# A change to a kernel

A Trainium2 kernel in raw Bass. Each change is traced through the code before it is run; then its result is given, and at the end why.

## The inputs

From the reference program:

~~~python
D_MODEL = 1024
BATCH = 1
SEQ = 256
DEPTH = 2
DEC_BATCH = 8
DEC_SEQ = 16
PAST_LEN = 256
CHUNK = 64
N_A = DEPTH // 2
N_B = DEPTH - N_A
GMLP_BLOCK = 128
D_GATE = 2 * D_MODEL
N_SG = 8
SG_W = D_GATE // N_SG
N_HEADS = 8
NOPE_DIM = 64
ROPE_DIM = 32
V_DIM = 64
Q_RANK = 384
KV_RANK = 256
ROPE_THETA = 10000.0
Q_BLOCK = 128
SCALE = (NOPE_DIM + ROPE_DIM) ** -0.5
N_EGROUPS = 4
EXPERTS_PER_GROUP = 4
N_EXPERTS = N_EGROUPS * EXPERTS_PER_GROUP
TOP_K = 2
D_EXPERT = 512
EPS = 1e-6
NEG = -1e30
kernel_name = 'yoco_gmlp_mla_hmoe_stream_step'
~~~

The reference program's inputs, by name, type and shape:

~~~text
x_prompt: float32 [1, 256, 1024]
x_sample: float32 [8, 16, 1024]
cache_ckv: float32 [8, 256, 256]
cache_krope: float32 [8, 256, 32]
norm_mix: float32 [2, 1024]
norm_ffn: float32 [2, 1024]
gm_w_in: float32 [1, 1024, 4096]
gm_b_in: float32 [1, 4096]
gm_ln_g: float32 [1, 2048]
gm_ln_b: float32 [1, 2048]
gm_w_s: float32 [1, 8, 128, 128]
gm_b_s: float32 [1, 8, 128]
gm_w_out: float32 [1, 2048, 1024]
gm_b_out: float32 [1, 1024]
kv_norm: float32 [1024]
w_dkv: float32 [1024, 288]
kv_a_norm: float32 [256]
k_rope_norm: float32 [32]
w_uk: float32 [256, 8, 64]
w_uv: float32 [256, 8, 64]
k_nope_norm: float32 [64]
w_dq: float32 [1, 1024, 384]
q_a_norm: float32 [1, 384]
w_uq: float32 [1, 384, 8, 96]
q_nope_norm: float32 [1, 64]
q_rope_norm: float32 [1, 32]
w_o: float32 [1, 512, 1024]
moe_w_group: float32 [2, 1024, 4]
moe_b_group: float32 [2, 4]
moe_w_expert: float32 [2, 1024, 16]
moe_b_expert: float32 [2, 16]
moe_w1: float32 [2, 16, 1024, 512]
moe_w3: float32 [2, 16, 1024, 512]
moe_w2: float32 [2, 16, 512, 1024]
~~~

## The kernel

This version passes the check below. Parts that the changes do not touch are left out, as marked.

~~~python
from contextlib import ExitStack
import numpy as np
import concourse.bass as bass
from concourse import mybir
ALU = mybir.AluOpType
ACT = mybir.ActivationFunctionType
AX = mybir.AxisListType
F32 = mybir.dt.float32
F32R = mybir.dt.float32r
I32 = mybir.dt.int32
U32 = mybir.dt.uint32
P = 128
TILES = 3
SAMPLE = 2
TOK = TILES * P
D = 1024
KD = D // P
# ... lines 18 to 21 left out
SEQ, DECB, DECS, PAST = 256, 8, 16, 256
CHUNK = 64
HEADS, NOPE, ROPE, VD = 8, 64, 32, 64
QK = NOPE + ROPE
QR, KVR = 384, 256
SCALE = QK ** -0.5
NG, EPG = 4, 4
NE = NG * EPG
DE = 512
KE = DE // P
EPS = 1e-6
BIG = 1e30
NEG = -1e30
SLOTS = 2 * TOK
CAP = 72
EXTRA = SLOTS // (CAP + 1)
ROWS = SLOTS + CAP
WCOL = 4096
N_IN, N_OUT = 8, 4
V_STORED, LAT_STORED = 16, 16 + 96
M_MOE = [N_IN + N_OUT, N_IN + N_OUT + 3 * NE]
C_ID, C_UP, C_ONE = 0, 128, 256
# ... lines 44 to 46 left out
C_IOTA = C_RANKW + 16
# ... lines 48 to 54 stand in the diff
    c[:, C_UP:C_UP + P] = np.triu(np.ones((P, P)), 1)
# ... lines 56 to 64 left out
    c[:, C_RANKW:C_RANKW + 16] = 32 - np.arange(16)
    c[:, C_IOTA:C_IOTA + 16] = np.arange(16)
    for x in range(2):
# ... lines 68 to 73 stand in the diff
    top = ExitStack()
    with top:
        def sem(name):
            return top.enter_context(nc.semaphore(name))
        def sb(name, shape, dt=F32, scope=top):
            return scope.enter_context(nc.sbuf_tensor(name, shape, dt))
        xrows = nc.dram_tensor("moe_xrows", (ROWS, D), F32, kind="Internal").ap()
        yrows = nc.dram_tensor("moe_yrows", (ROWS, D), F32, kind="Internal").ap()
        h = sb("h", [P, TILES, D])
        const = sb("const", [P, CONST_W])
        ident, upper, ones = const[:, C_ID:C_ID + P], const[:, C_UP:C_UP + P], const[:, C_ONE:C_ONE + P]
        with ExitStack() as before:
            raw = sb("raw", [P, 3, WCOL], F32, before)
        raw_lo = sb("raw_lo", [P, 3, WCOL], F32R)
        gain = sb("gain", [P, D])
# ... lines 89 to 94 stand in the diff
        dve_step, act_step = sem("dve_step"), sem("act_step")
        steps = {"dve": 0, "act": 0}
        def dve_link(v, ins):
            steps["dve"] += 1
            ins.then_inc(dve_step, 1)
            v.wait_ge(dve_step, steps["dve"])
        def act_link(a, ins):
            steps["act"] += 1
            ins.then_inc(act_step, 1)
            a.wait_ge(act_step, steps["act"])
# ... lines 105 to 128 left out
        def split_product(pe, m, outs, xh, xl, wh, wl, nk, halves, start=True, stop=True):
# ... lines 130 to 169 left out
        ld_const, ld_gain, ld_ws, ld_route = map(sem, ["ld_const", "ld_gain", "ld_ws", "ld_route"])
# ... lines 171 to 173 left out
        gm_xn, gm_xT, gm_xh, gm_xl = map(sem, ["gm_xn", "gm_xT", "gm_xh", "gm_xl"])
# ... lines 175 to 194 left out
        def gm_sync(sp):
# ... lines 196 to 203 left out
            for m in range(1, N_IN + N_OUT):
# ... lines 205 to 207 left out
                dst = raw_in(m % 2) if m < N_IN else raw_out(m % 2)
# ... lines 209 to 254 left out
        def gm_vector(v):
# ... lines 256 to 300 left out
            gate_pairs(v, 6)
# ... lines 302 to 307 stand in the diff
                else:
                    v.wait_ge(w_used, N_IN + N_OUT)
                nc.vector.tensor_tensor(h[:, t].rearrange("p (c n) -> p c n", c=2), h[:, t].rearrange("p (c n) -> p c n", c=2),
# ... lines 311 to 317 stand in the diff
            for p in (p0, p0 + 1):
# ... lines 319 to 328 left out
            for p in (p0, p0 + 1):
                v.wait_ge(uth_ready, p + 1)
                nc.vector.tensor_tensor(utl[:, 2 * p:2 * p + 2], u[:, 2 * p:2 * p + 2], uth[:, 2 * p:2 * p + 2].bitcast(F32),
                                        ALU.subtract).then_inc(utl_ready, 1)
# ... lines 333 to 350 left out
        def gm_scalar(a):
            a.wait_ge(ws_zeroed, 1)
            for t in range(TILES):
                a.wait_ge(ld_h[t], 16)
# ... lines 355 to 360 stand in the diff
            gm_split_h(a, 1)
# ... lines 362 to 410 left out
        def gm_tensor(pe):
# ... lines 412 to 423 left out
            def v_high(m, ks):
                wh, wl = views(m)
# ... lines 426 to 432 left out
            def v_low(m):
                wh, wl = views(m)
# ... lines 435 to 461 left out
            def u_chunks(g):
                m = N_V + g
                wh, wl = views(m)
# ... lines 465 to 512 left out
            def out_high(m, j, t):
                wh, wl = views(m)
# ... lines 515 to 521 left out
            def out_low(m, j, t):
                wh, wl = views(m)
# ... lines 524 to 545 left out
        moe = ExitStack()
        w_hi = [sb(f"moe_wh{i}", [P, WCOL], F32R, moe) for i in range(2)]
# ... lines 548 to 556 left out
        w_lo = [raw_lo[:, 0, :], raw_lo[:, 1, :], raw_lo[:, 2, :], low3[:], low4[:], low5[:]]
# ... lines 558 to 563 left out
        rows = sb("moe_rows", [P, 4, D], F32, moe)
        NT = NG + NE
        logit = sb("rt_logit", [P, TILES, NT], F32, moe)
# ... lines 567 to 585 stand in the diff
        ovt = sb("rt_over_table", [P, 2 * EXTRA + 1], F32, moe)
        ovt_i = sb("rt_over_table_i", [P, 2 * EXTRA + 1], I32, moe)
        moe.close()
        xT_rows = [rows[:, 3], spare[:, 0], rows[:, 3]]
        y_rows = [rows[:, i] for i in range(4)] + [spare[:, i] for i in range(2)]
        BX, BA, BB, BH, BY, BR = 0, 2, 3, 4, 5, 7
# ... lines 592 to 597 stand in the diff
        silu_done, hid_done = sem("silu_done"), sem("hid_done")
        hT_done, hh_ready, hl_ready = sem("hT_done"), sem("hh_ready"), sem("hl_ready")
        y_out, y_stored, y_final = sem("y_out"), sem("y_stored"), sem("y_final")
        y_back, combined = [sem(f"y_back{t}") for t in range(TILES)], sem("combined")
        over = [{k: sem(f"over{l}_{k}") for k in ("w", "x", "pe", "act", "hid", "st")} for l in range(2)]
# ... lines 603 to 608 stand in the diff
        def w_in_expert(l, name, e):
            w = A[name][l, bass.ds(e, 1)]
            return w.rearrange("o (p k) n -> p (o k) n", p=P)
# ... lines 612 to 681 stand in the diff
            with sp.Fori(0, EXTRA) as i:
# ... lines 683 to 688 stand in the diff
                        sp.dma_start(moe_w_view(raw[:, slot, :], KE if slot == 2 else KD),
# ... lines 690 to 696 stand in the diff
                step(e, e % 2, e // 2)
            with eng.Fori(0, (NE - 4) // 2) as i:
# ... lines 699 to 701 left out
        def is_first(e):
            return isinstance(e, int) and e == 0
        def is_last(e):
            return isinstance(e, int) and e == NE - 1
        def moe_pool(g, l):
            if l == 0:
                g.dma_start(xrows[SLOTS:ROWS], A["x_prompt"][0, 0:CAP, :]).then_inc(pad_written, 16)
                g.wait_ge(gm_xn, 2 * TILES)
# ... lines 710 to 712 left out
                g.dma_start(gain[:], A["kv_norm"].rearrange("(a n) -> a n", a=1).partition_broadcast(P)).then_inc(ld_kvg, 16)
# ... lines 714 to 726 stand in the diff
            t_ = tmp[:, :, 0:n]
            w = const[:, C_RANKW:C_RANKW + n].unsqueeze(1).to_broadcast(shape)
            dve_link(v, nc.vector.tensor_reduce(value, x, AX.X, ALU.max))
            dve_link(v, nc.vector.tensor_tensor(t_, x, value.unsqueeze(2).to_broadcast(shape), ALU.is_equal))
            dve_link(v, nc.vector.tensor_tensor(t_, t_, w, ALU.mult))
            dve_link(v, nc.vector.tensor_reduce(key, t_, AX.X, ALU.max))
            dve_link(v, nc.vector.tensor_tensor(out, t_, key.unsqueeze(2).to_broadcast(shape), ALU.is_equal))
# ... lines 734 to 741 left out
        def route_vector(v, l):
            inverse_of_roots(v)
            for t in range(TILES):
# ... lines 745 to 796 stand in the diff
            dve_link(v, nc.vector.tensor_scalar(o[:, 1], c0, 0.0, None, ALU.is_gt))
            for n in range(1, (TOK - 1) // CAP):
# ... lines 799 to 804 left out
            nc.vector.tensor_copy(ovt[0:1, 2 * EXTRA:2 * EXTRA + 1], o[:, 2, NE - 1:NE]).then_inc(dve_step, 1)
# ... lines 806 to 817 left out
        def route_scalar(a, l):
            def square(t):
                a.wait_ge(h_mixed, TILES * l + t + 1)
                act_link(a, nc.scalar.activation(squares_junk[:], h[:, t], ACT.Square, accum_out=stat[:, 0, t:t + 1]))
            def xT_copy(t):
                n = TILES * l + t
                a.wait_ge(rt_xT, n + 1)
                if t == 2:
                    a.wait_ge(rt_logits, n - 1)
# ... lines 827 to 835 stand in the diff
                                 scale=1.0 / D).then_inc(rms_ready, 1)
# ... lines 837 to 839 left out
            a.wait_ge(rt_picked, 2 * l + 2)
            nc.scalar.activation(ex[:], ex[:], ACT.Exp).then_inc(rt_exp, 1)
        def route_tensor(pe, l):
# ... lines 843 to 850 left out
            def logits(t):
# ... lines 852 to 855 left out
                last.then_inc(rt_logits, 1)
# ... lines 857 to 859 left out
            transpose_rows(2)
# ... lines 861 to 879 stand in the diff
            return ps[:, BX:BX + 2, 0:4 * CAP].rearrange("p b (k t) -> p b k t", t=CAP)
        def x_part(x):
            return x[:].rearrange("p (b k) t -> p b k t", b=2)
        def moe_scalar(a, l):
            E0 = NE * l
            def x_high(e, par):
                a.wait_ge(xT_done, E0 + e + 1)
                nc.scalar.activation(x_part(xsplit[par][0]), x_banks(), ACT.Copy).then_inc(xh_ready, 1)
            def hidden_high(e):
                a.wait_ge(hT_done, E0 + e + 1)
                nc.scalar.activation(hth[:], ps[:, BH, 0:KE * CAP].rearrange("p (k t) -> p k t", t=CAP), ACT.Copy
# ... lines 891 to 899 stand in the diff
                at_least(a, hid_done, E0 + e)
                nc.scalar.activation(sil[:], ps[0:CAP, BA], ACT.Silu).then_inc(silu_done, 1)
                if not is_first(e):
                    hidden_high(e - 1)
# ... lines 904 to 909 stand in the diff
                    moe_split_h(a, l, 4, 1, 4, 0)
                else:
# ... lines 912 to 920 stand in the diff
            with a.Fori(0, EXTRA) as i:
                with a.If(n_over > i):
                    a.wait_ge(s["pe"], 4 * i + 1)
                    nc.scalar.activation(rows[:, 1, 0:KD * CAP].rearrange("p (b k t) -> p b k t", b=2, t=CAP), x_banks(),
                                         ACT.Copy).then_inc(s["act"], 1)
# ... lines 926 to 928 left out
                    nc.scalar.activation(rows[:, 3, 0:KE * CAP], ps[:, BH, 0:KE * CAP], ACT.Copy).then_inc(s["act"], 1)
                    a.wait_ge(s["pe"], 4 * i + 4)
                    nc.scalar.activation(rows[0:CAP, 2].rearrange("p (b n) -> p b n", b=2), ps[0:CAP, BY:BY + 2],
                                         ACT.Copy).then_inc(s["act"], 1)
        def moe_vector(v, l):
            E0 = NE * l
            def x_low(e, par):
                v.wait_ge(xh_ready, E0 + e + 1)
                nc.vector.tensor_tensor(x_part(xsplit[par][1]), x_banks(), x_part(xsplit[par][0]).bitcast(F32),
                                        ALU.subtract).then_inc(xl_ready, 1)
            def hidden_low(e):
                v.wait_ge(hh_ready, E0 + e + 1)
# ... lines 941 to 946 stand in the diff
                    hidden_low(e - 1)
                moe_split_l(v, l, *([3, 0, 3] if is_first(e) else [3 * e + 2, 2, 5 if par else 2]))
                v.wait_ge(w_used, M_MOE[l] + (2 if is_first(e) else 3 * e + 1))
                v.wait_ge(silu_done, E0 + e + 1)
# ... lines 951 to 976 left out
# ... lines 977 to 990 stand in the diff
            def transpose_hidden(e):
                pe.wait_ge(hid_done, E0 + e + 1)
                at_least(pe, hl_ready, E0 + e)
                for k in range(KE):
# ... lines 995 to 1007 stand in the diff
                at_least(pe, silu_done, E0 + e)
                product_x(e, par, *([0, 0, 0] if f else [3 * e - 1, 2, 2 if par else 5]), BA).then_inc(w_used, 1)
                if not f:
# ... lines 1011 to 1017 stand in the diff
# ... lines 1018 to 1050 left out
        at = ExitStack()
        KC = 2 * P
# ... lines 1053 to 1056 left out
        krT = sb("at_krT", [QK, DECB + 1, KC], F32, at)
        rinv = sb("at_rinv", [P, DECB, KALL], F32, at)
        qa = sb("at_qa", [P, 2, DECB, HEADS * DECS], F32, at)
        sqT = qa[:].rearrange("p s b n -> p s (b n)")
        pcT = sb("at_pcT", [P, 2, HEADS, DECB, DECS], F32, at)
# ... lines 1062 to 1067 stand in the diff
        rot = raw[:, 2, WCOL - 2 * 24 * 16:].rearrange("p (i n c) -> p i n c", i=2, c=ROPE // 2)
        g_kva, g_kr = sb("at_g_kva", [P, KVR], F32, at), sb("at_g_kr", [P, ROPE], F32, at)
# ... lines 1070 to 1081 left out
        cTn = sb("at_cTn", [P, 2, P], F32, at)
        q_words = q_sb[:].rearrange("p t h n -> p (t h n)")
# ... lines 1084 to 1090 stand in the diff
        p_sb = work[:, 0:2].rearrange("p a n -> p (a n)")
# ... lines 1092 to 1101 left out
        ld_at2 = sem("ld_at2")
# ... lines 1103 to 1110 stand in the diff
        sm_o, pads_zeroed = sem("sm_o"), sem("pads_zeroed")
        at_xn, at_xT, at_xc, at_proj, at_projc = map(sem, ["at_xn", "at_xTd", "at_xc", "at_proj", "at_projc"])
# ... lines 1113 to 1120 left out
        at_y = sem("at_y")
# ... lines 1122 to 1128 left out
        def load_cached(sp, half):
            n = slice(8 * half, 8 * half + 8)
            sp.dma_start(cst[:, n, 0:KVR], A["cache_ckv"].rearrange("b (t p) r -> p (b t) r", p=P)[:, n]
                         ).then_inc(ld_cache[half], 16)
# ... lines 1133 to 1140 stand in the diff
            sp.dma_start(w_dkv, A["w_dkv"].rearrange("(k p) n -> p k n", p=P)).then_inc(ld_at, 16)
# ... lines 1142 to 1170 left out
        def scale_rows(v, x, a, b, st, gain_row=None):
            y = x[:, :, a:b]
            shape = [P, x.shape[1], b - a]
# ... lines 1174 to 1192 left out
        def at_vector(v):
# ... lines 1194 to 1238 left out
            shape = [P, TILES, HEADS, 16]
# ... lines 1240 to 1244 left out
            nc.vector.tensor_scalar(new_rinv[:], ps[:, 7, 0:P], 1.0 / NOPE, EPS, ALU.mult, ALU.add).then_inc(nw_rinv, 1)
# ... lines 1246 to 1257 left out
            nc.vector.tensor_copy(oT[0:VD, :, SEQ:], o3[0:VD, :, 0]).then_inc(at_o, 1)
# ... lines 1259 to 1267 stand in the diff
        def mean_squares(v, half):
            v.wait_ge(ch_ssq, 4 * half + 4)
            nc.vector.tensor_scalar(rinv[:, 4 * half:4 * half + 4, 0:KC], ps[:, 6:8].rearrange("p b (x k) -> p (b x) k", x=2),
                                    1.0 / NOPE, EPS, ALU.mult, ALU.add).then_inc(ch_rms, 1)
# ... lines 1272 to 1340 left out
        def at_scalar(a):
# ... lines 1342 to 1363 left out
            for t in range(TILES):
# ... lines 1365 to 1373 left out
                nc.scalar.activation(c_sb[:, t], ps[:, 4, 0:KVR + ROPE], ACT.Copy).then_inc(at_projc, 1)
                nc.scalar.activation(cq_sb[:, t], ps[:, 5, 0:QR], ACT.Copy).then_inc(at_projc, 1)
# ... lines 1376 to 1380 left out
            for t in range(TILES):
# ... lines 1382 to 1384 left out
                nc.scalar.activation(cqT[:], ps[:, 6, 0:QR].rearrange("p (k t) -> p k t", k=3), ACT.Copy).then_inc(at_cqTc, 1)
                a.wait_ge(at_qd, t + 1)
                nc.scalar.activation(q_sb[:, t].rearrange("p (b h) n -> p b (h n)", b=2), ps[:, 4:6, 0:QR], ACT.Copy
# ... lines 1388 to 1398 stand in the diff
                if t < SAMPLE:
                    nc.scalar.activation(qT[:, t].rearrange("p h n -> p (h n)"), src, ACT.Copy,
# ... lines 1401 to 1405 left out
            a.wait_ge(nw_rinv, 1)
            nc.scalar.activation(new_rinv[:], new_rinv[:], ACT.Sqrt).then_inc(sq_ready, 1)
# ... lines 1408 to 1465 left out
        def at_tensor(pe):
# ... lines 1467 to 1473 left out
            def turn_cache(b):
                if b:
                    pe.wait_ge(ch_c, 2 * b)
                for i in range(2):
                    row = cst[:, 2 * b + i]
# ... lines 1479 to 1552 left out
            pe.wait_ge(at_qc, TILES)
# ... lines 1554 to 1568 stand in the diff
            pe.wait_ge(at_qn, 1)
# ... lines 1570 to 1642 left out
            pe.wait_ge(sm_pcc, DECB)
# ... lines 1644 to 1651 left out
            for t in range(TILES):
                for c in range(2):
# ... lines 1654 to 1660 stand in the diff
                for k in range(2):
                    last = nc.tensor.transpose(ps[:, 0, k * P:(k + 1) * P], c_sb[:, n, k * P:(k + 1) * P], ident)
# ... lines 1663 to 1734 left out
def kernel(**inputs):
# ... lines 1736 to 1741 left out
    for name in _INS:
        a = _np.ascontiguousarray(inputs[name])
        arrays[f"in_{name}_dram"] = a
        ins[name] = nc.dram_tensor(f"in_{name}_dram", a.shape, _mybir.dt.from_np(a.dtype), kind="ExternalInput").ap()
    arrays["in_const_dram"] = constants()
    ins["const"] = nc.dram_tensor("in_const_dram", (P, CONST_W), _mybir.dt.float32, kind="ExternalInput").ap()
    for i, (shape, dtype) in enumerate(_OUTS):
# ... lines 1749 to 1753 left out
~~~

## The check

Each version is built for the chip and then run in the instruction-level simulator with its race detector on. The run must end, and the outputs must be finite and agree with the reference within bounds. A version can fail by a data race, a semaphore race, a deadlock, NaN or inf, wrong values, a read of memory that it has not written, or a refusal by the build. The simulator fills memory that was never written with NaN and refuses most reads of bytes that still belong to an earlier tile. The race detector takes semaphore waits and drains, with what follows from them, as order. Queue order serves between TensorE's matmuls and transposes, except in the row-tile case below; on another engine it does not order a compute instruction's write after an earlier compute instruction's read, whatever the distance. It also counts as data races, when nothing orders them, two engines on one PSUM bank and 32-partition quadrant, reads included; two matmuls from different row tiles of one tiling mode into one bank and quadrant; and two Pool instructions in which different Q7 cores both read or both write the same 16 partitions, the cores being counted from each operand's start partition. A wait on an engine's compute instruction covers its earlier compute instructions. Most reads of SBUF or PSUM bytes last written under another tensor's name are refused, padding included.

## Change 1, to the kernel above

~~~diff
--- before.py
+++ after.py
@@ -48,7 +48,8 @@
 C_HEADS = C_IOTA + 16
 C_OWN = C_HEADS + 224
 C_EPS = C_OWN + 240
-CONST_W = C_EPS + 1
+C_SLOT = C_EPS + 1
+CONST_W = C_SLOT + CAP
 def constants():
     c = np.zeros((P, CONST_W), np.float32)
     c[:, C_ID:C_ID + P] = np.eye(P)
@@ -68,6 +69,7 @@
         c[NOPE * x:NOPE * (x + 1), C_HEADS + 96 + DECS * x:C_HEADS + 96 + DECS * (x + 1)] = 1.0
     c[:, C_OWN:C_EPS] = NEG
     c[:, C_EPS] = EPS
+    c[:, C_SLOT:C_SLOT + CAP] = np.arange(1, CAP + 1)
     c[:, C_OWN + P - DECS:C_OWN + P] = 0.0
     return c
 def build(nc, A, O):
@@ -89,6 +91,7 @@
         stat = sb("stat", [P, 2, 4])
         wroute = sb("wroute", [P, 2, KD, NG + NE])
         broute = sb("broute", [P, 2, NG + NE])
+        sums = sb("rt_sums", [P, 2 * P], F32R)
         ps = top.enter_context(nc.psum_tensor("ps", [P, 8, 512], F32))
         raw_loaded = [sem(f"raw_loaded{i}") for i in range(6)]
         wh_ready, wl_ready, w_used = sem("wh_ready"), sem("wl_ready"), sem("w_used")
@@ -302,6 +305,7 @@
             for m in range(N_IN + 1, N_IN + N_OUT):
                 gm_split_l(v, m)
             moe_split_l(v, 0, 0, 0, 0)
+            nc.vector.memset(picked[:, TILES].bitcast(F32), 0.0).then_inc(gm_xn, 1)
             for t in range(TILES):
                 if t < TILES - 1:
                     v.wait_ge(part_done, 12 + t + 1)
@@ -311,7 +315,7 @@
                                         ps[:, 2 * t:2 * t + 2], ALU.add).then_inc(h_mixed, 1)
                 weigh_rows(v, 0, t)
         def gm_xl_part(v, t):
-            v.wait_ge(gm_xh, t + 1)
+            v.wait_ge(gm_xh, t + 2)
             nc.vector.tensor_tensor(xtl[:, :, t * P:(t + 1) * P], ps[:, 2 * t:2 * t + 2].rearrange("p b (k t) -> p (b k) t", t=P),
                                     xth[:, :, t * P:(t + 1) * P].bitcast(F32), ALU.subtract).then_inc(gm_xl, 1)
         def gate_pairs(v, p0):
@@ -355,6 +359,8 @@
                 act_link(a, nc.scalar.activation(squares[:, 0:D], h[:, t], ACT.Square, accum_out=stat[:, 0, t:t + 1]))
                 nc.scalar.activation(stat[:, 1, t:t + 1], stat[:, 0, t:t + 1], ACT.Sqrt, bias=gmst[:, 19:20],
                                      scale=1.0 / D).then_inc(rms_ready, 1)
+            a.wait_ge(ld_const, 32)
+            nc.scalar.activation(sums[:], const[:, C_UP:C_UP + 2 * P], ACT.Copy).then_inc(gm_xh, 1)
             for t in range(TILES):
                 gm_xh_part(a, t)
             gm_split_h(a, 0)
@@ -567,19 +573,23 @@
         gsel = sb("rt_group", [P, TILES, NG], F32, moe)
         pen = sb("rt_penalty", [P, TILES, NG], F32, moe)
         lem = sb("rt_in_group", [P, TILES, NE], F32, moe)
-        pick = [sb(f"rt_pick{i}", [P, TILES, NE], F32, moe) for i in range(2)]
+        pick = sb("rt_pick", [P, 2, TILES, NE], F32, moe)
         tmp = sb("rt_tmp", [P, TILES, NE], F32, moe)
         best = sb("rt_best", [P, 6, TILES], F32, moe)
         ex = sb("rt_exp", [P, TILES, NG + 1], F32, moe)
         wts = sb("rt_weight", [P, 2, TILES], F32, moe)
-        picked = sb("rt_picked", [P, TILES, NE], F32, moe)
+        picked = sb("rt_picked", [P, TILES + 1, NE], F32R, moe)
+        spot = sb("rt_spot", [P, TILES, NE], F32, moe)
+        both = sb("rt_both", [P, 2, TILES, NE], F32, moe)
         rank = sb("rt_rank", [P, TILES + 1, NE], F32, moe)
         cat = sb("rt_counts", [P, 2 * NE], F32, moe)
         first = sb("rt_first", [P, 2 * NE], F32, moe)
-        dst = sb("rt_dst", [P, TILES, 2], F32, moe)
+        dst = sb("rt_dst", [P, 2 * TILES], F32, moe)
         dst_i = sb("rt_dst_i", [P, TILES * 2], U32, moe)
         first_i = sb("rt_first_i", [P, NE], I32, moe)
-        squares_junk = sb("rt_squares", [P, D], F32, moe)
+        with ExitStack() as before:
+            squares_junk = sb("rt_squares", [P, D], F32, before)
+        hot = sb("rt_hot", [P, 2, TILES, CAP], F32, moe)
         ov = sb("rt_over", [P, 4, NE], F32, moe)
         ovb = sb("rt_over_block", [P, EXTRA, NE], F32, moe)
         ovb2 = sb("rt_over_block2", [P, EXTRA, NE], F32, moe)
@@ -592,6 +602,7 @@
         pad_written = sem("pad_written")
         rt_xn, rt_xT, rt_xTc, rt_logits = sem("rt_xn"), sem("rt_xT"), sem("rt_xTc"), sem("rt_logits")
         rt_exp, rt_picked, rt_rank = sem("rt_expd"), sem("rt_pickd"), sem("rt_rankd")
+        rt_hot = sem("rt_hotd")
         rt_dst, rt_table, scattered = sem("rt_dstd"), sem("rt_table"), sem("scattered")
         x_loaded = [sem("x_loaded0"), sem("x_loaded1")]
         xT_done, xh_ready, xl_ready = sem("xT_done"), sem("xh_ready"), sem("xl_ready")
@@ -603,6 +614,7 @@
         def at_least(eng, s, n):
             if not isinstance(n, int) or n > 0:
                 eng.wait_ge(s, n)
+        SLOT = [[2, 3, 4, 5, 0, 1], [0, 3, 4, 5, 1, 2]]
         RAW_BASE = [N_IN // 2 + N_OUT // 2] * 2 + [1] + [0] * 3
         def raw_count(l, slot, q):
             return RAW_BASE[slot] + NE // 2 * l + q + 1
@@ -612,70 +624,46 @@
         def moe_w_view(w, nk):
             return w.rearrange("p (k n) -> p k n", k=nk)
         def moe_sync(sp, l):
-            m0, E0 = M_MOE[l], NE * l
+            m0, E0, S = M_MOE[l], NE * l, SLOT[l]
             def load(name, e, j, slot):
                 if not (isinstance(j, int) and j < 6):
                     sp.wait_ge(w_used, m0 + j - 5)
                 sp.dma_start(moe_w_view(w_raw[slot], KE if name == "moe_w2" else KD),
                              w_in_expert(l, name, e)).then_inc(raw_loaded[slot], 16)
-            def load_x(e, par):
-                row = sp.value_load(first_i[0:1, bass.ds(e, 1)], min_val=0, max_val=SLOTS)
-                if not (isinstance(e, int) and e < 2):
-                    at_least(sp, xT_done, E0 + e - 1)
-                sp.dma_start(rows[0:CAP, par, :], xrows[bass.ds(row, CAP), :]).then_inc(x_loaded[par], 16)
-            def store_y(e, par):
-                row = sp.value_load(first_i[0:1, bass.ds(e, 1)], min_val=0, max_val=SLOTS)
-                at_least(sp, y_stored, 16 * (E0 + e))
-                if isinstance(e, int):
-                    sp.wait_ge(y_out, E0 + e + 1)
-                sp.dma_start(yrows[bass.ds(row, CAP), :], rows[0:CAP, 2 + par, :]).then_inc(y_stored, 16)
             if l == 0:
                 sp.wait_ge(utl_ready, PAIRS)
-                load("moe_w1", 1, 2, 2)
-                load("moe_w3", 1, 3, 3)
+                load("moe_w1", 0, 0, S[0])
+                load("moe_w3", 0, 1, S[1])
                 sp.wait_ge(stored, V_STORED)
-                load("moe_w2", 0, 4, 4)
-                load("moe_w1", 2, 5, 5)
+                load("moe_w1", 1, 2, S[2])
+                load("moe_w3", 1, 3, S[3])
                 sp.wait_ge(w_used, m0 - 1)
-                load("moe_w1", 0, 0, 0)
+                load("moe_w2", 0, 4, S[4])
                 sp.wait_ge(w_used, m0)
-                load("moe_w3", 0, 1, 1)
+                load("moe_w1", 2, 5, S[5])
             else:
                 sp.wait_ge(at_proj, TILES)
-                load("moe_w1", 0, 0, 0)
+                load("moe_w1", 0, 0, S[0])
                 sp.wait_ge(sm_o, 1)
-                load("moe_w3", 0, 1, 1)
-                load("moe_w3", 1, 3, 3)
-                load("moe_w2", 0, 4, 4)
-                load("moe_w1", 2, 5, 5)
-                sp.wait_ge(at_y, 1)
-                load("moe_w1", 1, 2, 2)
-            sp.wait_ge(scattered, 16 * 2 * TILES * (l + 1))
-            sp.wait_ge(pad_written, 16)
-            load_x(0, 0)
-            load_x(1, 1)
+                load("moe_w3", 0, 1, S[1])
+                load("moe_w1", 1, 2, S[2])
+                load("moe_w3", 1, 3, S[3])
+                load("moe_w2", 0, 4, S[4])
+                sp.wait_ge(at_y, TILES)
+                load("moe_w1", 2, 5, S[5])
             def of_expert(e, par):
                 if not (isinstance(e, int) and e == 2):
-                    load("moe_w1", e, 3 * e - 1, 2 if par else 5)
-                load_x(e, par)
-                load("moe_w3", e, 3 * e, 3 if par else 0)
-                load("moe_w2", e - 1, 3 * e + 1, 4 if par else 1)
-                if not (isinstance(e, int) and e < 4):
-                    store_y(e - 4, par)
+                    load("moe_w1", e, 3 * e - 1, S[2 if par else 5])
+                load("moe_w3", e, 3 * e, S[3 if par else 0])
+                load("moe_w2", e - 1, 3 * e + 1, S[4 if par else 1])
             for e in range(2, 5):
                 of_expert(e, e % 2)
             with sp.Fori(0, (NE - 6) // 2) as i:
                 of_expert(2 * i + 5, 1)
                 of_expert(2 * i + 6, 0)
             of_expert(NE - 1, 1)
-            load("moe_w2", NE - 1, 3 * NE - 1, 5)
-            for e in range(NE - 4, NE):
-                store_y(e, e % 2)
-            if l == 0:
-                load_cache(sp)
+            load("moe_w2", NE - 1, 3 * NE - 1, S[5])
             s = over[l]
-            sp.wait_ge(y_stored, 16 * (E0 + NE))
-            sp.wait_ge(wl_ready, m0 + 3 * NE)
             sp.wait_ge(rt_table, l + 1)
             n_over = sp.value_load(ovt_i[0:1, 2 * EXTRA:2 * EXTRA + 1], min_val=0, max_val=EXTRA)
             sp.sem_inc(s["st"], 16)
@@ -683,6 +671,8 @@
                 with sp.If(n_over > i):
                     e = sp.value_load(ovt_i[0:1, bass.ds(i, 1)], min_val=0, max_val=NE - 1)
                     row = sp.value_load(ovt_i[0:1, bass.ds(i + EXTRA, 1)], min_val=0, max_val=SLOTS)
+                    sp.wait_ge(y_stored, 16 * (E0 + NE))
+                    sp.wait_ge(w_used, m0 + 3 * NE)
                     at_least(sp, s["st"], 16 * i + 16)
                     sp.dma_start(rows[0:CAP, 0, :], xrows[bass.ds(row, CAP), :]).then_inc(s["x"], 16)
                     for slot, name in enumerate(("moe_w1", "moe_w3", "moe_w2")):
@@ -690,7 +680,10 @@
                                      w_in_expert(l, name, e)).then_inc(s["w"], 16)
                     at_least(sp, s["act"], 4 * i + 4)
                     sp.dma_start(yrows[bass.ds(row, CAP), :], rows[0:CAP, 2, :]).then_inc(s["st"], 16)
+            if l == 0:
+                load_cache(sp)
             at_least(sp, s["st"], 16 * n_over + 16)
+            sp.wait_ge(y_stored, 16 * (E0 + NE))
             sp.sem_inc(y_final, 1)
         def experts(eng, step):
             for e in range(3):
@@ -714,13 +707,24 @@
             g.wait_ge(rt_dst, l + 1)
             for t in range(TILES):
                 for k in range(2):
-                    g.indirect_dma_start(xrows[0:SLOTS], bass.IndirectOffsetOnAxis(ap=dst_i[:, 2 * t + k:2 * t + k + 1], axis=0),
+                    g.indirect_dma_start(xrows[0:SLOTS], bass.IndirectOffsetOnAxis(ap=dst_i[:, TILES * k + t:TILES * k + t + 1], axis=0),
                                          rows[:, t], None).then_inc(scattered, 16)
+            g.wait_ge(scattered, 16 * 2 * TILES * (l + 1))
+            g.wait_ge(pad_written, 16)
+            def load_x(e, par):
+                row = g.value_load(first_i[0:1, bass.ds(e, 1)], min_val=0, max_val=SLOTS)
+                g.wait_ge(xT_done, NE * l + (2 if isinstance(e, int) and e == 2 else e - 1))
+                g.dma_start(rows[0:CAP, par, :], xrows[bass.ds(row, CAP), :]).then_inc(x_loaded[par], 16)
+            for e in range(2, 4):
+                load_x(e, e % 2)
+            with g.Fori(0, NE // 2 - 2) as i:
+                load_x(2 * i + 4, 0)
+                load_x(2 * i + 5, 1)
             g.wait_ge(y_final, l + 1)
             for t in range(TILES):
                 for k in range(2):
                     g.indirect_dma_start(y_rows[2 * t + k], None, yrows[0:SLOTS],
-                                         bass.IndirectOffsetOnAxis(ap=dst_i[:, 2 * t + k:2 * t + k + 1], axis=0)
+                                         bass.IndirectOffsetOnAxis(ap=dst_i[:, TILES * k + t:TILES * k + t + 1], axis=0)
                                          ).then_inc(y_back[t], 16)
         def first_max(v, x, n, out, value, key):
             shape = [P, TILES, n]
@@ -745,52 +749,57 @@
                 v.wait_ge(rt_xT, TILES * l + t + 1)
                 dve_link(v, nc.vector.tensor_scalar(rows[:, t], rows[:, t], stat[:, 1, t:t + 1], None, ALU.mult))
             v.wait_ge(ld_route, 16 * 8)
-            v.wait_ge(rt_logits, TILES * (l + 1))
-            for t in range(TILES):
+            for t in range(TILES):
+                v.wait_ge(rt_logits, TILES * (l + 1))
                 dve_link(v, nc.vector.scalar_tensor_tensor(logit[:, t], ps[:, BR, 32 * t:32 * t + NT], stat[:, 1, t:t + 1],
                                                            broute[:, l, :], ALU.mult, ALU.add))
             lg, le = logit[:, :, 0:NG], logit[:, :, NG:NT]
             first_max(v, lg, NG, gsel[:], best[:, 0], best[:, 1])
-            dve_link(v, nc.vector.tensor_tensor(ex[:, :, 0:NG], lg, best[:, 0].unsqueeze(2).to_broadcast([P, TILES, NG]),
-                                                ALU.subtract))
             dve_link(v, nc.vector.tensor_scalar(pen[:], gsel[:], BIG, -BIG, ALU.mult, ALU.add))
             shape4 = [P, TILES, NG, EPG]
             lem4 = lem[:].rearrange("p t (g j) -> p t g j", g=NG)
             dve_link(v, nc.vector.tensor_tensor(lem4, le.rearrange("p t (g j) -> p t g j", g=NG),
-                                                gsel[:].unsqueeze(3).to_broadcast(shape4), ALU.mult))
-            dve_link(v, nc.vector.tensor_tensor(lem4, lem4, pen[:].unsqueeze(3).to_broadcast(shape4), ALU.add))
-            first_max(v, lem[:], NE, pick[0][:], best[:, 2], best[:, 3])
-            dve_link(v, nc.vector.scalar_tensor_tensor(lem[:], pick[0][:], -2 * BIG, lem[:], ALU.mult, ALU.add))
-            first_max(v, lem[:], NE, pick[1][:], best[:, 4], best[:, 5])
-            nc.vector.tensor_tensor(picked[:], pick[0][:], pick[1][:], ALU.add).then_inc(rt_picked, 1)
+                                                pen[:].unsqueeze(3).to_broadcast(shape4), ALU.add))
+            first_max(v, lem[:], NE, pick[:, 0], best[:, 2], best[:, 3])
+            dve_link(v, nc.vector.scalar_tensor_tensor(lem[:], pick[:, 0], -2 * BIG, lem[:], ALU.mult, ALU.add))
+            first_max(v, lem[:], NE, pick[:, 1], best[:, 4], best[:, 5])
+            nc.vector.tensor_tensor(picked[:, 0:TILES], pick[:, 0], pick[:, 1], ALU.add).then_inc(rt_picked, 1)
+            dve_link(v, nc.vector.tensor_tensor(ex[:, :, 0:NG], lg, best[:, 0].unsqueeze(2).to_broadcast([P, TILES, NG]),
+                                                ALU.subtract))
             nc.vector.tensor_tensor(ex[:, :, NG], best[:, 4], best[:, 2], ALU.subtract).then_inc(rt_picked, 1)
-            moe_split_l(v, l, *([1, 1, 1] if l == 0 else [2, 2, 2]))
             v.wait_ge(rt_rank, l + 1)
             dve_link(v, nc.vector.tensor_copy(rank[:], ps[:, BR, 128:192].rearrange("p (t e) -> p t e", e=NE)))
+            dve_link(v, nc.vector.scalar_tensor_tensor(spot[:], rank[:, 0:TILES], 1.0, picked[:, 0:TILES].bitcast(F32),
+                                                       ALU.add, ALU.mult))
+            expert_hot(v, 0)
             count = rank[:, TILES]
             dve_link(v, nc.vector.tensor_scalar(cat[:, 0:NE], count, float(CAP), None, ALU.min))
-            dve_link(v, nc.vector.tensor_tensor(cat[:, NE:], count, cat[:, 0:NE], ALU.subtract))
+            dve_link(v, nc.vector.tensor_scalar(cat[:, NE:], count, -float(CAP), 0.0, ALU.add, ALU.max))
             dve_link(v, nc.vector.tensor_tensor_scan(first[:], ones[:, 0:2 * NE], cat[:], 0.0, ALU.mult, ALU.add))
             dve_link(v, nc.vector.tensor_tensor(first[:], first[:], cat[:], ALU.subtract))
             shape = [P, TILES, NE]
-            dve_link(v, nc.vector.tensor_tensor(ov[:, 0], first[:, NE:], first[:, 0:NE], ALU.subtract))
-            dve_link(v, nc.vector.tensor_scalar(ov[:, 0], ov[:, 0], -float(CAP), None, ALU.add))
-            dve_link(v, nc.vector.tensor_scalar(tmp[:], rank[:, 0:TILES], float(CAP), None, ALU.is_ge))
-            dve_link(v, nc.vector.tensor_tensor(tmp[:], tmp[:], ov[:, 0:1].to_broadcast(shape), ALU.mult))
+            dve_link(v, nc.vector.scalar_tensor_tensor(ov[:, 0], first[:, NE:], -float(CAP), first[:, 0:NE], ALU.add, ALU.subtract))
+            dve_link(v, nc.vector.scalar_tensor_tensor(tmp[:], rank[:, 0:TILES], float(CAP), ov[:, 0:1].to_broadcast(shape),
+                                                       ALU.is_ge, ALU.mult))
             dve_link(v, nc.vector.tensor_tensor(tmp[:], tmp[:], rank[:, 0:TILES], ALU.add))
             dve_link(v, nc.vector.tensor_tensor(tmp[:], tmp[:], first[:, 0:NE].unsqueeze(1).to_broadcast(shape), ALU.add))
             for k in range(2):
-                dve_link(v, nc.vector.tensor_tensor(lem[:], pick[k][:], tmp[:], ALU.mult))
-                dve_link(v, nc.vector.tensor_reduce(dst[:, :, k], lem[:], AX.X, ALU.add))
+                steps["dve"] += 1
+                nc.vector.tensor_tensor(both[:, k], pick[:, k], tmp[:], ALU.mult).then_inc(dve_step, 1)
+            v.wait_ge(dve_step, steps["dve"])
+            dve_link(v, nc.vector.tensor_reduce(dst[:], both[:].rearrange("p k t e -> p (k t) e"), AX.X, ALU.add))
             dve_link(v, nc.vector.tensor_copy(first_i[:], first[:, 0:NE]))
-            nc.vector.tensor_copy(dst_i[:], dst[:].rearrange("p t k -> p (t k)")).then_inc(rt_dst, 1)
+            nc.vector.tensor_copy(dst_i[:], dst[:]).then_inc(rt_dst, 1)
+            expert_hot(v, 1)
             v.wait_ge(rt_exp, l + 1)
             dve_link(v, nc.vector.tensor_reduce(best[:, 0], ex[:, :, 0:NG], AX.X, ALU.add))
             dve_link(v, nc.vector.scalar_tensor_tensor(best[:, 1], ex[:, :, NG], 1.0, best[:, 0], ALU.add, ALU.mult))
             dve_link(v, nc.vector.reciprocal(wts[:, 0], best[:, 1]))
             dve_link(v, nc.vector.tensor_tensor(wts[:, 1], ex[:, :, NG], wts[:, 0], ALU.mult))
-            if l == 0:
-                moe_split_l(v, 0, 2, 2, 2)
+        def expert_hot(v, e):
+            shape = [P, TILES, CAP]
+            nc.vector.tensor_tensor(hot[:, e], const[:, C_SLOT:C_SLOT + CAP].unsqueeze(1).to_broadcast(shape),
+                                    spot[:, :, e].unsqueeze(2).to_broadcast(shape), ALU.is_equal).then_inc(rt_hot, 1)
         def table_vector(v):
             o = ov[0:1]
             c0 = cat[0:1, NE:]
@@ -827,9 +836,9 @@
                 nc.scalar.activation(xT_rows[t].rearrange("p (b n) -> p b n", b=2), ps[:, 2 * t:2 * t + 2], ACT.Copy
                                      ).then_inc(rt_xTc, 1)
             square(0)
+            square(1)
             xT_copy(0)
             xT_copy(1)
-            square(1)
             square(2)
             xT_copy(2)
             nc.scalar.activation(stat[:, 1, 0:TILES], stat[:, 0, 0:TILES], ACT.Sqrt, bias=const[:, C_EPS:C_EPS + 1],
@@ -861,19 +870,23 @@
             logits(1)
             logits(2)
             pe.wait_ge(rt_picked, 2 * l + 1)
-            for t in range(TILES + 1):
-                for s in range(min(t + 1, TILES)):
-                    last = nc.tensor.matmul(ps[:, BR, 128 + t * NE:128 + (t + 1) * NE], upper if s == t else ones,
-                                            picked[:, s], start=s == 0, stop=s == min(t, TILES - 1))
+            for s in range(TILES + 1):
+                if s == 0:
+                    last = nc.tensor.matmul(ps[:, BR, 128:192], sums[:, 0:P], picked[:], start=True, stop=False)
+                else:
+                    last = nc.tensor.matmul(ps[:, BR, 128 + s * NE:192], sums[:, P:], picked[:, 0:TILES + 1 - s], start=False,
+                                            stop=s == TILES)
             last.then_inc(rt_rank, 1)
-        def moe_split_h(a, l, j, hi, slot, q):
+        def moe_split_h(a, l, j, hi, r, q):
+            slot = SLOT[l][r]
             a.wait_ge(raw_loaded[slot], 16 * raw_count(l, slot, q))
             if isinstance(j, int) and j < 3:
                 a.wait_ge(w_used, M_MOE[l] - (1 if l == 0 and j == 0 else 0))
             else:
                 a.wait_ge(w_used, M_MOE[l] + j - 2)
             nc.scalar.activation(w_hi[hi][:], w_raw[slot], ACT.Copy).then_inc(wh_ready, 1)
-        def moe_split_l(v, l, j, hi, slot):
+        def moe_split_l(v, l, j, hi, r):
+            slot = SLOT[l][r]
             v.wait_ge(wh_ready, M_MOE[l] + j + 2)
             nc.vector.tensor_tensor(w_lo[slot], w_raw[slot], w_hi[hi][:].bitcast(F32), ALU.subtract).then_inc(wl_ready, 1)
         def x_banks():
@@ -891,9 +904,16 @@
                                      ).then_inc(hh_ready, 1)
             def y_copy(e, par):
                 a.wait_ge(w_used, M_MOE[l] + (3 * NE if is_last(e) else 3 * e + 5))
+                if is_first(e):
+                    a.wait_ge(scattered, 16 * 2 * TILES * (l + 1))
                 at_least(a, y_stored, 16 * (E0 + e - 1))
                 nc.scalar.activation(rows[0:CAP, 2 + par].rearrange("p (b n) -> p b n", b=2), ps[0:CAP, BY:BY + 2],
                                      ACT.Copy).then_inc(y_out, 1)
+            def store_y(e, par):
+                row = a.value_load(first_i[0:1, bass.ds(e, 1)], min_val=0, max_val=SLOTS)
+                at_least(a, y_stored, 16 * (E0 + e))
+                a.wait_ge(y_out, E0 + e + 1)
+                a.dma_start(yrows[bass.ds(row, CAP), :], rows[0:CAP, 2 + par, :]).then_inc(y_stored, 16)
             x_high(0, 0)
             def step(e, par, m):
                 a.wait_ge(w_used, M_MOE[l] + (1 if is_first(e) else 3 * e))
@@ -904,6 +924,7 @@
                 moe_split_h(a, l, *([3, 0, 3, 0] if is_first(e) else [3 * e + 2, 2, 5 if par else 2, m]))
                 if is_last(e):
                     y_copy(e - 1, 1 - par)
+                    store_y(e - 1, 1 - par)
                     return
                 x_high(e + 1, 1 - par)
                 if is_first(e):
@@ -912,9 +933,12 @@
                     moe_split_h(a, l, 3 * e + 3, 0, 0 if par else 3, m + par)
                     y_copy(e - 1, 1 - par)
                     moe_split_h(a, l, 3 * e + 4, 1, 1 if par else 4, m + par)
+                    store_y(e - 1, 1 - par)
+            a.wait_ge(rt_dst, l + 1)
             experts(a, step)
             hidden_high(NE - 1)
             y_copy(NE - 1, 1)
+            store_y(NE - 1, 1)
             a.wait_ge(rt_table, l + 1)
             n_over = a.value_load(ovt_i[0:1, 2 * EXTRA:2 * EXTRA + 1], min_val=0, max_val=EXTRA)
             s = over[l]
@@ -941,6 +965,9 @@
                 nc.vector.tensor_tensor(htl[:], ps[:, BH, 0:KE * CAP].rearrange("p (k t) -> p k t", t=CAP),
                                         hth[:].bitcast(F32), ALU.subtract).then_inc(hl_ready, 1)
             x_low(0, 0)
+            if l == 0:
+                moe_split_l(v, 0, 1, 1, 1)
+            moe_split_l(v, l, 2, 2, 2)
             table_vector(v)
             def step(e, par, m):
                 if not is_first(e):
@@ -977,14 +1004,14 @@
         def moe_tensor(pe, l):
             E0, m0 = NE * l, M_MOE[l]
             def transpose_x(e, par):
-                pe.wait_ge(x_loaded[par], 8 * (E0 + e - par) + 16)
+                pe.wait_ge(x_loaded[par], 112 * l + 8 * (e - par))
                 at_least(pe, xl_ready, E0 + e)
                 for k in range(KD):
                     last = nc.tensor.transpose(ps[:, BX + k // 4, (k % 4) * CAP:(k % 4 + 1) * CAP],
                                                rows[0:CAP, par, k * P:(k + 1) * P], ident[0:CAP, 0:CAP])
                 last.then_inc(xT_done, 1)
-            def product_x(e, par, j, hi, slot, bank):
-                wh, wl = moe_w_view(w_hi[hi][:], KD), moe_w_view(w_lo[slot], KD)
+            def product_x(e, par, j, hi, r, bank):
+                wh, wl = moe_w_view(w_hi[hi][:], KD), moe_w_view(w_lo[SLOT[l][r]], KD)
                 xh, xl = xsplit[par]
                 return split_product(pe, m0 + j, [[ps[0:CAP, bank]]], lambda t, k: xh[:, k], lambda t, k: xl[:, k],
                                      wh, wl, KD, 1)
@@ -995,13 +1022,21 @@
                     last = nc.tensor.transpose(ps[:, BH, k * CAP:(k + 1) * CAP], hid[:, k * P:(k + 1) * P],
                                                ident[0:CAP, 0:CAP])
                 last.then_inc(hT_done, 1)
-            def product_y(e, j, hi, slot):
+            def product_y(e, j, hi, r):
                 pe.wait_ge(hl_ready, E0 + e + 1)
                 at_least(pe, y_out, E0 + e)
-                wh, wl = moe_w_view(w_hi[hi][:], KE), moe_w_view(w_lo[slot], KE)
+                wh, wl = moe_w_view(w_hi[hi][:], KE), moe_w_view(w_lo[SLOT[l][r]], KE)
                 split_product(pe, m0 + j, [[ps[0:CAP, BY], ps[0:CAP, BY + 1]]], lambda t, k: hth[:, k],
                               lambda t, k: htl[:, k], wh, wl, KE, 2).then_inc(w_used, 1)
-            transpose_x(0, 0)
+            def gather_x(e):
+                pe.wait_ge(rt_hot, 2 * l + e + 1)
+                at_least(pe, xl_ready, E0 + e)
+                for k in range(KD):
+                    for t in range(TILES):
+                        last = nc.tensor.matmul(ps[:, BX + k // 4, (k % 4) * CAP:(k % 4 + 1) * CAP], rows[:, t, k * P:(k + 1) * P],
+                                                hot[:, e, t], start=t == 0, stop=t == TILES - 1)
+                last.then_inc(xT_done, 1)
+            gather_x(0)
             def step(e, par, m):
                 f = is_first(e)
                 pe.wait_ge(xl_ready, E0 + e + 1)
@@ -1011,7 +1046,9 @@
                     transpose_hidden(e - 1)
                 at_least(pe, hid_done, E0 + e)
                 product_x(e, par, *([1, 1, 1] if f else [3 * e, 0, 3 if par else 0]), BB).then_inc(w_used, 1)
-                if not is_last(e):
+                if f:
+                    gather_x(1)
+                elif not is_last(e):
                     transpose_x(e + 1, 1 - par)
                 if not f:
                     product_y(e - 1, 3 * e + 1, 1, 4 if par else 1)
@@ -1062,6 +1099,7 @@
         wukT = pcT[0:QK].rearrange("p s h b q -> p (s h b q)").rearrange("p (h n) -> p h n", h=HEADS)
         gain2 = sb("at_gain", [P, D], F32, at)
         work = sb("at_work", [P, 4, D], F32, at)
+        oT = sb("at_oT", [P, 4, TOK], F32, at)
         c_sb = sb("at_c", [P, TILES, KVR + ROPE], F32, at)
         q_sb = sb("at_q", [P, TILES, HEADS, QK], F32, at)
         kr = sb("at_krope", [P, TILES, ROPE], F32, at)
@@ -1084,7 +1122,6 @@
         s_sb = q_words[:, 0:2 * KALL].rearrange("p (a k) -> p a k", a=2)
         psT = q_words[:, 2 * KALL:4 * KALL].rearrange("p (a k) -> p a k", a=2)
         sst = sb("at_sample_stat", [P, 2, 3], F32, at)
-        oT = sb("at_oT", [P, 4, TOK], F32, at)
         rmax = sb("at_rmax", [P, HEADS], F32, at)
         rsum = sb("at_rsum", [P, HEADS], F32, at)
         at.close()
@@ -1103,8 +1140,8 @@
         ld_cache = [sem("ld_cache0"), sem("ld_cache1")]
         uk_T, uk_Tc, ch_T, ch_c, ch_K, ch_sq, ch_ssq, ch_rms, ch_rinv = map(
             sem, ["uk_T", "uk_Tc", "ch_T", "ch_cd", "ch_K", "ch_sqd", "ch_ssq", "ch_rmsd", "ch_rinvd"])
-        nw_T, nw_Tc, nw_K, nw_sq, nw_ssq, nw_rinv, sq_ready = map(
-            sem, ["nw_T", "nw_Tc", "nw_K", "nw_sqd", "nw_ssq", "nw_rinvd", "sq_readyd"])
+        nw_product, nw_copy, nw_ssq, nw_rinv, sq_ready = map(
+            sem, ["nw_product", "nw_copy", "nw_ssq", "nw_rinvd", "sq_readyd"])
         qa_done, qa_copied = sem("qa_done"), sem("qa_copied")
         sm_s, sm_step, sm_max, sm_exp, sm_rsum, sm_p, sm_pT, sm_pTc, sm_pc, sm_pcc = map(
             sem, ["sm_s", "sm_step", "sm_maxd", "sm_expd", "sm_rsum", "sm_p", "sm_pT", "sm_pTc", "sm_pc", "sm_pcc"])
@@ -1133,8 +1170,10 @@
             sp.dma_start(cst[:, n, KVR:], A["cache_krope"].rearrange("b (t p) r -> p (b t) r", p=P)[:, n]
                          ).then_inc(ld_cache[half], 16)
         def load_cache(sp):
+            sp.wait_ge(w_used, M_MOE[0] + 3 * NE - 1)
+            load_cached(sp, 0)
+            sp.wait_ge(w_used, M_MOE[0] + 3 * NE)
             sp.dma_start(w_uk[:], A["w_uk"].rearrange("(k p) h n -> p k (h n)", p=P)).then_inc(ld_cache[0], 16)
-            load_cached(sp, 0)
         def at_sync(sp):
             for t in range(TILES):
                 sp.wait_ge(y_back[t], 32)
@@ -1259,9 +1298,9 @@
             nc.vector.tensor_copy(oT[VD:P, :, SEQ:], o3[VD:P, :, 1]).then_inc(at_o, 1)
             moe_split_l(v, 1, 0, 0, 0)
             moe_split_l(v, 1, 1, 1, 1)
-            v.wait_ge(at_y, 1)
             v.wait_ge(stored, LAT_STORED)
             for t in range(TILES):
+                v.wait_ge(at_y, t + 1)
                 nc.vector.tensor_tensor(h[:, t].rearrange("p (c n) -> p c n", c=2), h[:, t].rearrange("p (c n) -> p c n", c=2),
                                         ps[:, 2 * t:2 * t + 2], ALU.add).then_inc(h_mixed, 1)
                 weigh_rows(v, 1, t)
@@ -1388,11 +1427,11 @@
                                      ).then_inc(at_qc, 1)
             root(a, ast[:, 10:58])
             key_tiles(a)
-            a.wait_ge(nw_T, 1)
-            nc.scalar.activation(cTn[:].rearrange("p s k -> p (s k)"), ps[:, 6, 0:2 * P], ACT.Copy).then_inc(nw_Tc, 1)
-            nc.scalar.activation(krT[NOPE:QK, DECB, 0:P], ps[NOPE:QK, 6, 2 * P:3 * P], ACT.Copy).then_inc(nw_Tc, 1)
-            a.wait_ge(nw_K, 1)
-            nc.scalar.activation(sqT[:, 0, 0:512], ps[:, 3], ACT.Square).then_inc(nw_sq, 1)
+            a.wait_ge(nw_product, 1)
+            nc.scalar.activation(cTn[:].rearrange("p s k -> p (s k)"), ps[:, 6, 0:2 * P], ACT.Copy).then_inc(nw_copy, 1)
+            nc.scalar.activation(krT[NOPE:QK, DECB, 0:P], ps[NOPE:QK, 6, 2 * P:3 * P], ACT.Copy).then_inc(nw_copy, 1)
+            a.wait_ge(nw_product, 2)
+            nc.scalar.activation(sqT[:, 0, 0:512], ps[:, 3], ACT.Square).then_inc(nw_copy, 1)
             for t in range(TILES):
                 a.wait_ge(at_qT, t + 1)
                 src = ps[0:QK, 0:2].rearrange("p c n -> p (c n)")
@@ -1554,15 +1593,15 @@
             expand(pe)
             for s in range(2):
                 nc.tensor.transpose(ps[:, 6, s * P:(s + 1) * P], c_sb[:, SAMPLE, s * P:(s + 1) * P], ident)
-            nc.tensor.transpose(ps[0:QK, 6, 2 * P:3 * P], c_sb[:, SAMPLE, KVR - NOPE:], ident).then_inc(nw_T, 1)
-            pe.wait_ge(nw_Tc, 2)
+            nc.tensor.transpose(ps[0:QK, 6, 2 * P:3 * P], c_sb[:, SAMPLE, KVR - NOPE:], ident).then_inc(nw_product, 1)
+            pe.wait_ge(nw_copy, 2)
             pe.wait_ge(at_v, NEW)
             for hp in range(4):
                 for s in range(2):
                     last = nc.tensor.matmul(ps[:, 3, hp * P:(hp + 1) * P], w_uk[:, s, hp * P:(hp + 1) * P], cTn[:, s],
                                             start=s == 0, stop=s == 1)
-            last.then_inc(nw_K, 1)
-            pe.wait_ge(nw_sq, 1)
+            last.then_inc(nw_product, 1)
+            pe.wait_ge(nw_copy, 3)
             for hp in range(4):
                 last = nc.tensor.matmul(ps[:, 7, 0:P], head_sums(hp), sqT[:, 0, hp * P:(hp + 1) * P], start=hp == 0, stop=hp == 3)
             last.then_inc(nw_ssq, 1)
@@ -1654,7 +1693,7 @@
                     for k in range(4):
                         last = nc.tensor.matmul(ps[:, 2 * t + c], oT[:, k, t * P:(t + 1) * P],
                                                 w_o[:, k, c * 512:c * 512 + 512], start=k == 0, stop=k == 3)
-            last.then_inc(at_y, 1)
+                last.then_inc(at_y, 1)
         def expand(pe):
             def turn(n):
                 at_least(pe, at_cTc, n)
~~~

### Trace

1. Hunks in order.
- The constants gain `C_SLOT`, 72 columns holding 1..72. `sums` (F32R, 1 KiB) is added.
- `gm_vector` zeroes `picked[:, TILES]` and increments `gm_xn`. ACT fills `sums` and increments `gm_xh`; `gm_xl_part` waits one higher.
- `pick`, `picked`, `spot`, `both`, `dst` and `hot` are reshaped or added. `squares_junk` now shares space with what follows it.
- `rt_hot` is new. `SLOT` remaps weight slots per layer.
- x loads move from SP to Pool and y stores from SP to ACT. Experts 0 and 1 are gathered by matmul.
- The routing arithmetic is shortened, and the rank sums become four wide matmuls in bank 7.
- `at_y` counts per tile, `oT` moves, the cache load moves, and `nw_*` semaphores merge.

2. Rank sums. `C_UP`=128 and `C_ONE`=256 are adjacent, so `sums[:, 0:P]` is the strict upper triangle and `sums[:, P:]` is ones. At s=0, columns 128:192 get U·p0, U·p1, U·p2, U·0 with `start=True`. At s=1, columns 144:192 add p0, p1, p2; at s=2, 160:192 add p0, p1; at s=3, 176:192 add p0. Tile 3 holds p0+p1+p2, the total count. The Trainium skill's PSUM page says a matmul without `first_mm` adds where bits are set; s=0 set all 64 columns. Values 0 and 1 survive F32R. Vector has finished reading logits from bank 7 before `rt_picked`.

3. Who writes `picked[:, TILES]`? The memset in `gm_vector`, under that name, and the later `rt_picked` increment covers it for PE. Is it intact for layer 1? The `at` scope reuses the closed `moe` scope, and no second memset is printed. The exact offsets depend on lines 1053-1056 and 1070-1081, left out. No printed write demonstrably lands there, so this is residual risk. The same holds for overlap with gmlp buffers at the memset.

4. `gm_xh` becomes 1 after `sums`, then 2, 3, 4 for tiles 0, 1, 2. `gm_xl_part` waits t+2, which matches. Other waiters of `gm_xh` would be in left-out PE lines; a wait through `gm_xl` would cover the high part. `gm_xn` gets an extra increment late, and Pool's wait for 6 is a lower bound; printed lines give no conflict. `ld_const` reaching 32 rests on omitted loads.

5. Space under `squares_junk`. `hot` is 2·3·72·4=1728 bytes, then `ov` 256, `ovb` 640, `ovb2` 640 and two small tables: all inside the old 4096 bytes. Does an ACT square race with a Vector write there? `rms_ready` comes after all squares, and Vector passes it in `inverse_of_roots` before writing `hot`. In layer 1 the squares follow `h_mixed`, which is behind attention and every layer-0 reader. That reuse is ordered.

6. Gather. `spot`=(rank+1)·picked, so the slot comparison with 1..72 places rank 0 in column 0. `rows[:, t]` (128 tokens) times `hot` (128×72) yields the transposed x in banks 0 and 1. Each k finishes its three-matmul group before the next `start` clears bits, so no partial sum is lost. Unused slots are zero and later stores overwrite them in expert order. The scaled rows are `dve_link`ed before `rt_hot`.

7. Does anything overwrite `rows` during gather 1? Pool's `load_x(2)` waits `xT_done` 2 in layer 0, and `load_x(3)` waits 3-1=2. Both gathers are complete, and Pool waited for 96 on `scattered`. e=4 waits 3, when expert 2 is transposed; e=15 waits 14. `y_copy(0)` writes `rows[:,2]` after `w_used` m0+5, issued after gather 1 on PE, and after `scattered`. `y_copy(1)` follows on ACT.

8. `x_loaded` counts: seven loads per parity, 112 per layer. PE waits 16 for e=2 and e=3, 32 for e=4, and 112 for e=14 and 15; layer 1 starts at 112+16. One load per parity is outstanding at each wait, since the next needs the transpose. There is no ambiguous count.

9. Stores. ACT waits `rt_dst` before reading `first_i`. `store_y(e)` waits 16(E0+e) and `y_out` E0+e+1, so DMA reads finished data and DRAM writes are serial. `y_copy(e)` waits 16(E0+e-1), so the store of e-2 from the same buffer has ended. At e=15 it waits for 14 completed stores, which exist. The overflow loads wait for all 16.

10. Slots, layer 0: j=0,1 use 2,3 after `utl_ready`; j=2,3 use 4,5 after `V_STORED`; j=4 uses 0 at m0-1; j=5 uses 1 at m0. These physical slots retain their former release waits. Layer 1: slot 0 after `at_proj`, 3,4,5,1 after `sm_o`, 2 after the third `at_y`; again each slot keeps its release. Eight loads per slot per layer agree with `raw_count`.

11. Split order: Vector does j=0 in gmlp, then 1 and 2 after `x_low(0,0)`. In layer 1, j=0,1 are in attention and 2 follows. `x_low` needs gather 0 and ACT's copy; neither needs these low splits, so no printed cycle exists. PE's product waits are served in increasing j.

12. Routing math: unselected groups become about -1e30, selected unchanged. Excess is max(count-72,0). `dst` is k-major, and both indirect DMAs index `TILES*k+t`. The two `both` products touch different halves and are awaited before reduction.

13. `at_y` per tile: Vector takes banks 2t while PE writes later banks. `oT` moves in the same change, ahead of `c_sb`. Its absolute offset depends on omitted allocations. `nw_product` 1,2 and `nw_copy` 2,3 match their producers.

14. Cache loading now follows the overflow loop, whose store waits for ACT's fourth activation, and waits `w_used` 47 and 48 in expert terms. Final `y_stored` covers the returned rows.

15. The printed counts and orders all close. The riskiest new access is PE's read of `rows` against Pool's reload, closed by `g.wait_ge(xT_done, ...)`. The persistent zero tile of `picked` and the moved `oT` depend on unseen layout and hold back certainty. The forecast is a pass.

Verdict before the run: it passes the check (chance of passing: 70 in 100).

### Result

The version read memory that it had not written, or went out of bounds.

~~~text
RuntimeError: Attempt to read data for sbuf tensor rt_picked (id: 56) accessed memory that's potentially conflicting with
  - at_kcat (line 81, 
~~~

## Trying a fix

The message, cut after `at_kcat (line 81,`, refuses a read of `rt_picked` (id 56) because its bytes conflict with attention's `at_kcat`. The rank matmul at `s == 0` reads all of `picked[:]`, tile `TILES` included. In layer 1 `route_vector` rewrites only `picked[:, 0:TILES]`; the change zeroes tile `TILES` once, in `gm_vector`. Between the layers attention uses the space of the closed `moe` scope, so `at_kcat` likely covers those bytes, and the layer 1 read meets them. Step 3 saw the single memset but left it as a risk. A repair can zero the tile again, under its own name, after attention and before the layer's first `rt_picked` increment. Beside the other `picked` write is the natural place. `sums`, also written once, is allocated in the `top` scope and needs nothing.

~~~diff
--- before.py
+++ after.py
@@ -764,4 +764,6 @@
             dve_link(v, nc.vector.scalar_tensor_tensor(lem[:], pick[:, 0], -2 * BIG, lem[:], ALU.mult, ALU.add))
             first_max(v, lem[:], NE, pick[:, 1], best[:, 4], best[:, 5])
+            if l == 1:
+                dve_link(v, nc.vector.memset(picked[:, TILES].bitcast(F32), 0.0))
             nc.vector.tensor_tensor(picked[:, 0:TILES], pick[:, 0], pick[:, 1], ALU.add).then_inc(rt_picked, 1)
             dve_link(v, nc.vector.tensor_tensor(ex[:, :, 0:NG], lg, best[:, 0].unsqueeze(2).to_broadcast([P, TILES, NG]),
~~~

In layer 1 the zero tile is written after Vector has waited for `at_y` and `rt_logits`, and before `rt_picked`, which the rank matmuls await; they then read only `picked` data. `dve_link` keeps its own count, and `gm_xn` stays as it was. No space is added. What remains is a second fault behind this one: the per-tile `at_y` lets layer 1 write over attention buffers sooner, and omitted allocations decide that. A pass is more likely than not. Chance of passing: 77 in 100.

The patched version passed the check.

The run confirms that zeroing tile `TILES` again before layer 1's rank matmuls removes the refusal, and that no second fault shows in this check; the patched version was not run on a chip. The patch cures the fault and keeps the whole change. It adds one `memset` in layer 1 that Vector waits out. The message names `at_kcat`, and the patch writes only tile `TILES` again, so conflicting bytes lay in that tile. The declaration of `at_kcat` is left out and the message is cut after its name, so which bytes it covers, and whether other tensors lie there too, cannot be read here.

## Why change 1 failed

The rule that decides the case is that most reads of SBUF or PSUM bytes last written under another tensor's name are refused until the bytes are written again under the reader's own. It comes from the check. Before the change every tile of `picked` was written in each layer ahead of the rank matmuls, so the space could be lent to attention between the layers.

On a chip, by the code's arithmetic, U times the leftover tile enters columns 176:192, the total counts behind `cat`, `first` and `dst`, so nonzero leftovers give wrong layer-1 routing (not run).

The trace in hindsight. Step 3 went wrong. It asked the right question, "Is it intact for layer 1?", and then closed with "No printed write demonstrably lands there, so this is residual risk". It had itself said that the `at` scope reuses the closed `moe` scope, and then gave too little weight to an overlap that it could not place. The `U·0` in step 2 rests on the same point: it holds in layer 0, but in layer 1 only if the tile is still zero.

The printed code shows `moe.close()`, then `at = ExitStack()` with large tensors, among them `krT` at 9·256·4 = 9216 bytes per partition, `work` at 16 KiB and `oT` at 6 KiB. Exact offsets were not needed to rank a value held across a reused scope as the likeliest failure.

Step 15 then named the reload of `rows` as the riskiest access, although steps 7 and 8 had closed it, and forecast a pass. The patched version left that reload alone and passed.

To carry over. When a tensor from a scope whose space is reused gains a part that is written once and read in every layer, check that this part is written again after the other scope has used the space and before it is next read, or that it lies where the other scope never writes.
